# A change to a kernel

A Trainium2 kernel in Tile. Each change is traced through the code before it is run; then its result is given, and at the end why.

## The inputs

From the reference program:

~~~python
D_MODEL = 1024
BATCH = 1
SEQ = 1024
DEPTH = 2
DEC_BATCH = 8
DEC_SEQ = 4
PAST_LEN = 8192
PAGE_SIZE = 128
D_INNER = 2 * D_MODEL
LRU_BLOCK = 128
LRU_HEADS = D_INNER // LRU_BLOCK
LRU_CONV_W = 4
LRU_C = 8.0
CCM_CONV_W = 31
N_LRU = (DEPTH + 1) // 2
N_CCM = DEPTH // 2
RMS_EPS = 1e-6
LN_EPS = 1e-5
kernel_name = 'hawk_conformer_hybrid_step'
_first_inputs = setup_inputs
_narrow_inputs = setup_inputs
~~~

The reference program's inputs, by name, type and shape:

~~~text
x_prompt: float32 [1, 1024, 1024]
x_sample: float32 [8, 4, 1024]
state_lru_conv: float32 [1, 8, 3, 2048]
state_lru_h: float32 [1, 8, 2048]
state_ccm_conv: float32 [1, 8, 30, 2048]
norm_g: float32 [2, 1024]
final_norm_g: float32 [1024]
lru_w_in: float32 [1, 1024, 4096]
lru_conv_w: float32 [1, 4, 2048]
lru_conv_b: float32 [1, 2048]
lru_w_a: float32 [1, 16, 128, 128]
lru_b_a: float32 [1, 2048]
lru_w_i: float32 [1, 16, 128, 128]
lru_b_i: float32 [1, 2048]
lru_lam: float32 [1, 2048]
lru_w_out: float32 [1, 2048, 1024]
ccm_w_in: float32 [1, 1024, 6144]
ccm_b_in: float32 [1, 6144]
ccm_dw_w: float32 [1, 31, 2048]
ccm_dw_b: float32 [1, 2048]
ccm_ln_g: float32 [1, 2048]
ccm_ln_b: float32 [1, 2048]
ccm_w_out: float32 [1, 2048, 1024]
ccm_b_out: float32 [1, 1024]
~~~

## The kernel

This version passes the check below. Lines that stand in the diff are not repeated here, as marked.

~~~python
import numpy as np
import concourse.bacc as bacc
import concourse.bass as bass
import concourse.tile as tile
from concourse import mybir
from concourse.bass_utils import run_bass_kernel_spmd
F = mybir.dt.float32
FR = mybir.dt.float32r
AF = mybir.ActivationFunctionType
OP = mybir.AluOpType
AX = mybir.AxisListType
D = 1024
DI = 2048
NP = 1024
NB, NS = 8, 4
NT = NP + NB * NS
C = 352
NCH = NT // C
KD, KI = D // 128, DI // 128
W0, W1 = 4, 31
SLOT = 1088
NSLOT = 45
# ... lines 23 to 35 stand in the diff
    from contextlib import ExitStack
# ... lines 37 to 45 stand in the diff
            return sl.tile([128, SLOT], dt, tag="s", name=name)[:, :n]
        def small(dt=F, name="g", n=C):
# ... lines 48 to 55 stand in the diff
        def at(t, fn, *a):
            ev.append((t, len(ev), fn, a))
        def flush():
            for _, _, fn, a in sorted(ev, key=lambda e: e[:2]):
                fn(*a)
            ev.clear()
        par = cp.tile([128, PAR], F, name="par")
        ident = cp.tile([128, 128], F, name="ident")
        ones = cp.tile([128, 1], F, name="ones")
        avg = cp.tile([128, 128], F, name="avg")
        c8 = cp.tile([128, 2, KI], F, name="c8")
        st_conv = cp.tile([128, KI, (NB + 1) * (W0 - 1)], F, name="st_conv")
        st_h = cp.tile([128, KI, NB + 1], F, name="st_h")
# ... lines 69 to 75 stand in the diff
        state = {"load": 0, "conv": 0}
# ... lines 77 to 83 stand in the diff
            while state["conv"] <= n and state["conv"] < len(seq):
# ... lines 85 to 98 stand in the diff
            for i, (wh, wl, ah, al) in enumerate(terms):
                pe.matmul(ps, wh, ah, start=(i == 0), stop=False)
                pe.matmul(ps, wh, al, start=False, stop=False)
                pe.matmul(ps, wl, ah, start=False, stop=(i == n - 1))
        def in_terms(w, hn, c):
            h, l = w
# ... lines 105 to 111 stand in the diff
            v, y, u = (sm[:, 12 * (i % 2) + 3 * q:12 * (i % 2) + 3 * q + 3] for q in range(3))
            dve.tensor_scalar(v, st[:, 0:3], 1.0 / dim, eps, op0=OP.mult, op1=OP.add)
            act.activation(u, v, AF.Sqrt)
            dve.reciprocal(y, u)
            dve.tensor_mul(u, y, y)
            dve.tensor_mul(u, u, v)
            dve.tensor_scalar(u, u, -0.5, 1.5, op0=OP.mult, op1=OP.add)
            dve.tensor_mul(y, y, u)
            return y
        def bcast(y, out):
            for s, o in enumerate(SUB):
                pe.transpose(out[:, o:o + 128], y[:, s:s + 1].to_broadcast([128, 128]), ident)
        def sumsq(a, xs, first, add):
            if first:
                act.activation(a, xs, AF.Square)
            else:
                q = small(name="sq")
                act.activation(q, xs, AF.Square)
# ... lines 130 to 213 stand in the diff
                n = NP - c * C
                act.activation(pad[:, 3 + c * C:3 + NP], ps[:, :n], AF.Copy)
                act.activation(sv(pad[:, NP + 3:], 7)[:, :, 3:7], sv(ps[:, n:C], NS), AF.Copy)
        def conv0(s, k):
# ... lines 218 to 224 stand in the diff
                return
            acc = B["acc", s]
            w = P("conv_w", s * W0 + k)
# ... lines 228 to 241 stand in the diff
        def xc_split(s):
            split(("xcs", s), B["xc", s], dve)
        def gate_w(s):
            r = small(name="graw", n=256)
            sp.dma_start(r, wg[s])
            h = small(FR, "gwh", 256)
            l = small(FR, "gwl", 256)
            act.activation(h, r, AF.Copy)
# ... lines 250 to 275 stand in the diff
        def chain(s, q):
# ... lines 277 to 290 stand in the diff
                act.activation(B["q", s], B["q", s], AF.Sqrt)
            elif q == 3:
                b, a = B["q", s], B["a", s]
                dve.tensor_mul(b, b, i)
                h0 = P("h0", s * NB, NB)
                dve.tensor_mul(h0, h0, a[:, smp])
                dve.tensor_add(b[:, smp], b[:, smp], h0)
                dve.memset(a[:, smp], 0.0)
            elif q == 4:
                h = r
                dve.tensor_tensor_scan(h, B["a", s], B["q", s], 0.0, op0=OP.mult, op1=OP.add)
                pool.tensor_copy(st_h[:, s, 0:1], h[:, NP - 1:NP])
                pool.tensor_copy(st_h[:, s, 1:], h[:, NP + NS - 1:NT:NS])
# ... lines 304 to 355 stand in the diff
        def ev_gate(s):
            nonlocal t
# ... lines 358 to 403 stand in the diff
        zn = 0
        for j in range(5, KI):
            order += [("g", j), ("v", j)]
            if (j - 5) % 4 != 3:
                order.append(("z", zn))
                zn += 1
        order += [("z", j) for j in range(zn, KI)]
        seq += [win1[{"g": KI, "v": 0, "z": 2 * KI}[q] + j] for q, j in order]
# ... lines 412 to 424 stand in the diff
            elif q == "v":
                act.activation(o, ps[:, :C], AF.Identity, bias=P("b_in", j))
            else:
                act.activation(o, ps[:, :C], AF.Silu, bias=P("b_in", 2 * KI + j))
                if c == NCH - 1:
# ... lines 430 to 437 stand in the diff
            dve.tensor_mul(s3[:, :, W1 - 1:], sv(v[:, NP:], NS), sv(g[:, NP:], NS))
            dve.tensor_mul(cpad[:, W1 - 1:], v[:, :NP], g[:, :NP])
            act.dma_start(o_cp[j], cpad[:, NP:])
            act.dma_start(o_cs[j].rearrange("p (b t) -> p b t", t=NS), s3[:, :, W1 - 1:])
        M = [0, 4, 6, 8] + [9] * (KI - 4)
        cv = []
# ... lines 444 to 450 stand in the diff
                B["part", j] = p
            else:
                pool.tensor_add(B["part", j], B["part", j], p)
# ... lines 454 to 460 stand in the diff
                y = B.pop(("part", j))
# ... lines 462 to 468 stand in the diff
            dve.scalar_tensor_tensor(o, x, dw(j, k), y, op0=OP.mult, op1=OP.add)
# ... lines 470 to 476 stand in the diff
            pool.tensor_mul(t_.rearrange("p (b t w) -> p b t w", b=NB, t=NS), win, wb)
        def smp_red(j):
            o = B["o", j][:, NP:]
            dve.tensor_reduce(o, B.pop(("st", j)).rearrange("p (n w) -> p n w", w=W1), axis=AX.X, op=OP.add)
            dve.tensor_scalar(o, o, P("dw_b", j), None, op0=OP.add)
        def csum(j):
            if j == 0:
                B["sum", 0] = slot(name="sum", n=NT)
            elif j == 1:
                pool.tensor_add(B["sum", 0], B["o", 0], B["o", 1])
            else:
# ... lines 488 to 494 stand in the diff
                t += UNIT
                at(t, l1_evac, q, j, c)
        ready[0] = t
        wi += 2
        for q, j in order[2:]:
            for c in range(NCH):
                at(t, l1_unit, q, j, wi, c)
                t += UNIT
                at(t, l1_evac, q, j, c)
            wi += 1
# ... lines 505 to 511 stand in the diff
            lead = min(PER, st - ready[j] - 2.0)
            at(ready[j] + 0.6, glu, j)
            for k in range(M[j]):
                at(st - lead + (lead - 2.0) * k / M[j], prod, j, k)
# ... lines 516 to 616 stand in the diff
    v = v.reshape(v.shape[:-1] + (n, 128))
    r = v.ndim
    return v.transpose((r - 1, r - 2) + tuple(range(r - 2))).reshape(128, -1)
def _slabs(w):
    n = w.shape[1] // 128
    return np.ascontiguousarray(w.reshape(KD, 128, n, 128).transpose(2, 1, 0, 3)).reshape(n, 128, D)
def kernel(**a):
    a = {k: np.asarray(v) for k, v in a.items()}
    x = np.concatenate([a["x_prompt"].reshape(NP, D), a["x_sample"].reshape(NB * NS, D)], 0)
    xT = np.ascontiguousarray(x.T).reshape(KD, 128, NT)
    vals = {
        "norm_g": np.concatenate([_cm(a["norm_g"][0]), _cm(a["norm_g"][1])], 1),
        "final_g": _cm(a["final_norm_g"]),
        "conv_w": _cm(a["lru_conv_w"][0]), "conv_b": _cm(a["lru_conv_b"][0]),
        "b_a": _cm(a["lru_b_a"][0]), "b_i": _cm(a["lru_b_i"][0]), "lam": _cm(a["lru_lam"][0]),
        "b_in": _cm(a["ccm_b_in"][0]), "dw_b": _cm(a["ccm_dw_b"][0]),
        "ln_g": _cm(a["ccm_ln_g"][0]), "ln_b": _cm(a["ccm_ln_b"][0]), "b_out": _cm(a["ccm_b_out"][0]),
        "h0": _cm(a["state_lru_h"][0]), "hist0": _cm(a["state_lru_conv"][0]), "dw_w": _cm(a["ccm_dw_w"][0]),
    }
    par = np.ascontiguousarray(np.concatenate([vals[n] for n, _ in _W], 1))
    hist = a["state_ccm_conv"][0]
    wg = np.concatenate([a["lru_w_a"][0], a["lru_w_i"][0]], 2)
# ... lines 639 to 645 stand in the diff
    }
    ins = {k: np.ascontiguousarray(v) for k, v in ins.items()}
    outs = {
        "yT": (KD, 128, NT), "o_lconv": (128, KI * 27), "o_lh": (128, KI * 9),
        "o_cp": (KI, 128, W1 - 1), "o_cs": (KI, 128, NB * NS), "o_ch": (NB, W1 - 1 - NS, DI),
    }
    nc = bacc.Bacc("TRN2", target_bir_lowering=False, num_devices=1)
    args = {k: nc.dram_tensor(k, v.shape, F, kind="ExternalInput").ap() for k, v in ins.items()}
    args.update({k: nc.dram_tensor(k, s, F, kind="ExternalOutput").ap() for k, s in outs.items()})
    with tile.TileContext(nc) as tc:
        build(tc, **args)
    r = run_bass_kernel_spmd(nc, [ins], core_ids=[0]).results[0]
    y = r["yT"].reshape(D, NT).T
    lc = r["o_lconv"].reshape(128, KI, NB + 1, W0 - 1).transpose(2, 3, 1, 0).reshape(NB + 1, W0 - 1, DI)
    lh = r["o_lh"].reshape(128, KI, NB + 1).transpose(2, 1, 0).reshape(NB + 1, DI)
    cpo = r["o_cp"].reshape(DI, W1 - 1).T
    cso = r["o_cs"].reshape(DI, NB, NS).transpose(1, 2, 0)
    ch = r["o_ch"]
    c_ = np.ascontiguousarray
    return (c_(y[:NP]).reshape(1, NP, D), c_(y[NP:]).reshape(NB, NS, D),
            c_(lc[0]).reshape(1, 1, W0 - 1, DI), c_(lh[0]).reshape(1, 1, DI),
            c_(cpo).reshape(1, 1, W1 - 1, DI), c_(lc[1:]).reshape(1, NB, W0 - 1, DI),
            c_(lh[1:]).reshape(1, NB, DI),
            np.concatenate([ch, cso], 1).reshape(1, NB, W1 - 1, DI))
~~~

## The check

Each version is built for the chip and then run in the instruction-level simulator with its race detector on. The run must end, and the outputs must be finite and agree with the reference within bounds. A version can fail by a data race, a semaphore race, a deadlock, NaN or inf, wrong values, a read of memory that it has not written, or a refusal by the build. The simulator fills memory that was never written with NaN and refuses most reads of bytes that still belong to an earlier tile. Tile gives a tile its slot at its first write; tiles of one tag take their slots in the order in which the code first writes them, while other ready work may be reordered; a deadlock over slots is found when the kernel is built.

## Change 1, to the kernel above

~~~diff
--- before.py
+++ after.py
@@ -23,13 +23,18 @@
 SUB = (0, 128, 224)
 RMS_EPS, LN_EPS = 1e-6, 1e-5
 _W = [("norm_g", 2 * KD), ("final_g", KD), ("conv_w", KI * W0), ("conv_b", KI), ("b_a", KI), ("b_i", KI),
-      ("lam", KI), ("b_in", 3 * KI), ("dw_b", KI), ("ln_g", KI), ("ln_b", KI), ("b_out", KD),
-      ("h0", KI * NB), ("hist0", KI * NB * (W0 - 1)), ("dw_w", KI * W1)]
-OFF, PAR = {}, 0
-for _n, _w in _W:
-    OFF[_n] = PAR
-    PAR += _w
-def build(tc, xT, par_d, win0, wg, wout0, win1, wout1, hist1, hist1n,
+      ("lam", KI), ("b_in", 3 * KI), ("dw_b", KI), ("ln_g", KI), ("ln_b", KI), ("b_out", KD)]
+_S = [("h0", KI * NB), ("hist0", KI * NB * (W0 - 1))]
+_L = [("dw_w", KI * W1)]
+def _offsets(parts):
+    off, n = {}, 0
+    for name, w in parts:
+        off[name] = n
+        n += w
+    return off, n
+OFF, PAR = _offsets(_W)
+OFF_S, PAR_S = _offsets(_S)
+def build(tc, xT, par_d, ps_d, pl_d, win0, wg, wout0, win1, wout1, hist1, hist1n,
           yT, o_lconv, o_lh, o_cp, o_cs, o_ch):
     nc = tc.nc
     pe, act, dve, pool, sp = nc.tensor, nc.scalar, nc.vector, nc.gpsimd, nc.sync
@@ -37,9 +42,17 @@
     ctx = ExitStack()
     with ctx:
         cp = ctx.enter_context(tc.tile_pool(name="consts", bufs=1))
-        gp = ctx.enter_context(tc.tile_pool(name="small", bufs=5))
+        gp = ctx.enter_context(tc.tile_pool(name="small", bufs=6))
         sl = ctx.enter_context(tc.tile_pool(name="slots", bufs=NSLOT))
         pp = ctx.enter_context(tc.tile_pool(name="psum", bufs=4, space=bass.MemoryType.PSUM))
+        px = {}
+        def psum_pool(name, bufs):
+            if "ctx" in px:
+                px.pop("ctx").close()
+            px["ctx"] = ExitStack()
+            px["pool"] = px["ctx"].enter_context(tc.tile_pool(
+                name=name, bufs=bufs, space=bass.MemoryType.PSUM, reuse_waits="tile"))
+        psum_pool("aux", 4)
         dr = ctx.enter_context(tc.tile_pool(name="scratch", bufs=1, space=bass.MemoryType.DRAM))
         ctx.enter_context(tc.manual_schedule())
         def slot(dt=F, name="s", n=SLOT):
@@ -48,8 +61,10 @@
             return gp.tile([128, C], dt, tag="g", name=name)[:, :n]
         def bank(name="mm"):
             return pp.tile([128, 512], F, tag="mm", name=name)
-        def bank2(name="cv"):
-            return pp.tile([128, 1024], F, tag="cv", name=name, bufs=2)
+        def aux(name):
+            return px["pool"].tile([128, 512], F, tag="aux", name=name)
+        def bank2(name):
+            return px["pool"].tile([128, 1024], F, tag="cv", name=name)
         def cs(c):
             return slice(c * C, c * C + C)
         ev = []
@@ -69,7 +84,12 @@
         sm = cp.tile([128, 64], F, name="sm")
         x1d = dr.tile([KD, 128, NT], F, name="x1d")
         zd = dr.tile([KI, 128, NT], F, name="zd")
+        lay = {}
         def P(name, i, n=1):
+            if name in OFF_S:
+                return lay[0][:, OFF_S[name] + i:OFF_S[name] + i + n]
+            if name == "dw_w":
+                return lay[1][:, i:i + n]
             return par[:, OFF[name] + i:OFF[name] + i + n]
         seq = []
         raws, hls = {}, {}
@@ -77,7 +97,7 @@
         def w_load(n):
             while state["load"] <= n and state["load"] < len(seq):
                 i = state["load"]
-                raws[i] = slot(name="wraw", n=1024)
+                raws[i] = slot(name=f"wraw{i}_", n=1024)
                 sp.dma_start(raws[i], seq[i])
                 state["load"] += 1
         def w_conv(n, split=False):
@@ -85,14 +105,14 @@
                 i = state["conv"]
                 w_load(i)
                 r = raws.pop(i)
-                h, l = slot(FR, "wh", 1024), slot(FR, "wl", 1024)
+                h, l = slot(FR, f"wh{i}_", 1024), slot(FR, f"wl{i}_", 1024)
                 act.activation(h, r, AF.Copy)
                 (dve if split else pool).tensor_sub(l, r, h.bitcast(F))
                 hls[i] = (h, l)
                 state["conv"] += 1
         def w_use(n, ahead=1):
             w_conv(n + ahead)
-            w_load(n + ahead + 2)
+            w_load(n + ahead + 1)
             return hls[n]
         def mm(ps, terms):
             n = len(terms)
@@ -105,7 +125,7 @@
             return [(h[:, k * 128:k * 128 + 128], l[:, k * 128:k * 128 + 128],
                      hn[k][0][:, cs(c)], hn[k][1][:, cs(c)]) for k in range(KD)]
         def rstd(accs, dim, eps, i):
-            st = bank("st")
+            st = aux("st")
             for s, o in enumerate(SUB):
                 for q, a in enumerate(accs):
                     pe.matmul(st[:, s:s + 1], a[:, o:o + 128], ones, start=(q == 0), stop=(q == len(accs) - 1))
@@ -130,84 +150,94 @@
                 add.tensor_add(a, a, q)
         x1 = []
         hn0, hn1 = [], []
-        w_in0 = lambda s: win0[s]
-        for s in range(KI):
-            if s == KI - 1:
-                seq += [win0[s], win0[KI + s], wout0[6, 0], wout0[6, 1], wout0[7, 0], wout0[7, 1]]
-            elif s == KI - 2:
-                seq += [win0[s], win0[KI + s]]
-            else:
-                seq += [win0[s], win0[KI + s]]
-                if s >= 2:
-                    seq.append(wout0[s // 2 - 1, s % 2])
+        seq += [win0[0], win0[KI], win0[1], win0[KI + 1]]
+        for s in range(2, KI - 1):
+            seq += [win0[s], win0[KI + s]]
+            if s == 3:
+                seq += [wout0[0, 0], wout0[0, 1]]
+            elif 4 <= s < KI - 2:
+                seq.append(wout0[s // 2 - 1, s % 2])
+        seq += [win0[KI - 1], wout0[6, 0], win0[2 * KI - 1], wout0[6, 1], wout0[7, 0], wout0[7, 1]]
         n0 = len(seq)
         x1.extend(slot(name=f"x1_{k}", n=NT) for k in range(KD))
+        pool.dma_start(par, par_d)
         for c in range(NCH):
             for k in range(KD):
-                (sp if k % 2 == 0 else act).dma_start(x1[k][:, cs(c)], xT[k][:, cs(c)])
+                sp.dma_start(x1[k][:, cs(c)], xT[k][:, cs(c)])
+            if c < 2:
+                w_load(2 * c + 1)
             if c == 0:
-                pool.dma_start(par, par_d)
-                w_load(0)
+                lay[0] = cp.tile([128, KI * W1 + KI], F, tag="lay", name="lay0")
+        pool.dma_start(lay[0][:, :PAR_S], ps_d)
         pool.memset(ones, 1.0)
         pool.memset(avg, 1.0 / DI)
-        ii = sm[:, 60:61]
         pool.memset(ident, 0.0)
         pool.affine_select(ident, ident, pattern=[[-1, 128]], compare_op=OP.not_equal, fill=1.0,
                            base=0, channel_multiplier=1)
-        w_load(1)
         hn0.extend((slot(FR, "hh", NT), slot(FR, "hl", NT)) for _ in range(KD))
-        def rms_sum(acc, c, k, add):
-            sumsq(acc, x1[k][:, cs(c)], k == 0, add)
-        def hn_make(hn, g0, c, k, pb, low):
-            h, l = hn[k][0][:, cs(c)], hn[k][1][:, cs(c)]
-            tmp = small(name="hn")
-            dve.scalar_tensor_tensor(tmp, x1[k][:, cs(c)], P("norm_g", g0 + k), pb[:, :C], op0=OP.mult, op1=OP.mult)
-            act.activation(h, tmp, AF.Copy)
-            low.tensor_sub(l, tmp, h.bitcast(F))
-        for c in range(NCH):
-            acc = small(name="acc")
+        B = {}
+        def rms_sum(c, i, add, k=None):
+            if i < 2:
+                B["acc", c, i] = small(name="acc")
+            sumsq(B["acc", c, i % 2], x1[i if k is None else k][:, cs(c)], i < 2, add)
+        def rms_stat(c):
+            y = rstd([B.pop(("acc", c, 0)), B.pop(("acc", c, 1))], D, RMS_EPS, c)
+            B["pb", c] = aux("pb")
+            bcast(y, B["pb", c])
+        def hn_mul(c, k, g0):
+            t_ = B["hn", c, k] = small(name="hn")
+            dve.scalar_tensor_tensor(t_, x1[k][:, cs(c)], P("norm_g", g0 + k), B["pb", c][:, :C],
+                                     op0=OP.mult, op1=OP.mult)
+        def hn_high(hn, c, k):
+            act.activation(hn[k][0][:, cs(c)], B["hn", c, k], AF.Copy)
+        def hn_low(hn, c, k, eng):
+            eng.tensor_sub(hn[k][1][:, cs(c)], B.pop(("hn", c, k)), hn[k][0][:, cs(c)].bitcast(F))
+        def ev_hn(t_, hn, c, g0, step):
             for k in range(KD):
-                rms_sum(acc, c, k, dve)
-            y = rstd([acc], D, RMS_EPS, c)
-            pb = bank("pb")
-            bcast(y, pb)
+                at(t_ + step * k, hn_mul, c, k, g0)
+                at(t_ + step * k + 0.5, hn_high, hn, c, k)
+                at(t_ + step * k + 2 * step + 0.1, hn_low, hn, c, k, dve if k % 2 else pool)
+        for c, b in enumerate((3.0, 13.0, 23.0)):
             for k in range(KD):
-                hn_make(hn0, 0, c, k, pb, dve if k % 2 else pool)
+                at(b + 0.45 * k, rms_sum, c, k, dve)
+            at(b + 5.0, rms_stat, c)
             if c == 0:
-                w_conv(0, True)
-        lam, nlam = P("lam", 0, KI), sm[:, 24:24 + KI]
-        lt = slot(name="lt", n=8 * KI)
-        L_ = [lt[:, q * KI:q * KI + KI] for q in range(8)]
-        act.activation(L_[0], lam, AF.Abs)
-        act.activation(L_[1], L_[0], AF.Sigmoid, scale=-1.0)
-        dve.tensor_scalar(L_[2], L_[1], -1.0, 2.0, op0=OP.mult, op1=OP.add)
-        dve.reciprocal(L_[3], L_[2])
-        dve.tensor_mul(L_[4], L_[1], L_[3])
-        dve.tensor_mul(L_[5], L_[4], L_[4])
-        dve.tensor_scalar(L_[6], L_[5], 2.0 / 17, 2.0 / 15, op0=OP.mult, op1=OP.add)
-        for q in range(6, -1, -1):
-            dve.tensor_mul(L_[6], L_[6], L_[5])
-            dve.tensor_scalar(L_[6], L_[6], 2.0 / (2 * q + 1), None, op0=OP.add)
-        dve.tensor_mul(L_[6], L_[6], L_[4])
-        dve.tensor_scalar(L_[7], lam, -1.0, 0.0, op0=OP.mult, op1=OP.max)
-        dve.tensor_add(L_[6], L_[6], L_[7])
-        dve.tensor_scalar(c8[:, 0], L_[6], 8.0, None, op0=OP.mult)
-        dve.tensor_scalar(c8[:, 1], L_[6], -8.0, None, op0=OP.mult)
-        B = {}
+                at(b + 5.1, w_conv, 0, True)
+                at(b + 9.0, w_conv, 1, True)
+            ev_hn(b + 7.2, hn0, c, 0, 0.6)
+        def softplus():
+            lam = P("lam", 0, KI)
+            lt = small(name="lt")
+            L_ = [lt[:, q * KI:q * KI + KI] for q in range(8)]
+            act.activation(L_[0], lam, AF.Abs)
+            act.activation(L_[1], L_[0], AF.Sigmoid, scale=-1.0)
+            dve.tensor_scalar(L_[2], L_[1], -1.0, 2.0, op0=OP.mult, op1=OP.add)
+            dve.reciprocal(L_[3], L_[2])
+            dve.tensor_mul(L_[4], L_[1], L_[3])
+            dve.tensor_mul(L_[5], L_[4], L_[4])
+            dve.tensor_scalar(L_[6], L_[5], 2.0 / 17, 2.0 / 15, op0=OP.mult, op1=OP.add)
+            for q in range(6, -1, -1):
+                dve.tensor_mul(L_[6], L_[6], L_[5])
+                dve.tensor_scalar(L_[6], L_[6], 2.0 / (2 * q + 1), None, op0=OP.add)
+            dve.tensor_mul(L_[6], L_[6], L_[4])
+            dve.tensor_scalar(L_[7], lam, -1.0, 0.0, op0=OP.mult, op1=OP.max)
+            dve.tensor_add(L_[6], L_[6], L_[7])
+            dve.tensor_scalar(c8[:, 0], L_[6], 8.0, None, op0=OP.mult)
+            dve.tensor_scalar(c8[:, 1], L_[6], -8.0, None, op0=OP.mult)
         def sv(ap, n):
             return ap.rearrange("p (b t) -> p b t", t=n)
         def xb_unit(s, wi, c):
+            w_ = w_use(wi)
             if c == 0:
-                B["pad", s] = slot(name="pad", n=NP + 3 + NB * 7)
+                B["pad", s] = slot(name=f"pad{s}", n=NP + 3 + NB * 7)
                 pad = B["pad", s]
                 pool.memset(pad[:, 0:3], 0.0)
                 pool.tensor_copy(sv(pad[:, NP + 3:], 7)[:, :, 0:3], sv(P("hist0", s * NB * 3, NB * 3), 3))
-                B["w"] = w_use(wi)
-            ps = bank()
-            mm(ps[:, :C], in_terms(B["w"], hn0, c))
-            B["ps", s, c] = ps
+            ps = bank(f"xp{s}_{c}_")
+            mm(ps[:, :C], in_terms(w_, hn0, c))
+            B["ps", "x", s, c] = ps
         def xb_evac(s, c):
-            pad, ps = B["pad", s], B.pop(("ps", s, c))
+            pad, ps = B["pad", s], B.pop(("ps", "x", s, c))
             if c < NCH - 1:
                 act.activation(pad[:, 3 + c * C:3 + c * C + C], ps[:, :C], AF.Copy)
             else:
@@ -218,7 +248,7 @@
             pad = B["pad", s]
             n = NP + 3 + NB * 7 - 3
             if k == 0:
-                acc = B["acc", s] = slot(name="acc", n=n)
+                acc = B["acc", s] = slot(name=f"acc{s}", n=n)
                 act.activation(acc, pad[:, 0:n], AF.Identity, scale=P("conv_w", s * W0), bias=P("conv_b", s))
                 pool.tensor_copy(st_conv[:, s, 0:3], pad[:, NP:NP + 3])
                 pool.tensor_copy(sv(st_conv[:, s, 3:], 3), sv(pad[:, NP + 3:], 7)[:, :, 4:7])
@@ -228,14 +258,14 @@
             if k < W0 - 1:
                 dve.scalar_tensor_tensor(acc, pad[:, k:k + n], w, acc, op0=OP.mult, op1=OP.add)
                 return
-            xc = B["xc", s] = slot(name="xc", n=NT)
+            xc = B["xc", s] = slot(name=f"xc{s}", n=NT)
             dve.scalar_tensor_tensor(xc[:, :NP], pad[:, 3:NP + 3], w, acc[:, :NP], op0=OP.mult, op1=OP.add)
             a4 = bass.AP(tensor=acc.tensor, offset=acc.offset + NP + 3, ap=[acc.ap[0], [7, NB], [1, NS]])
             dve.scalar_tensor_tensor(sv(xc[:, NP:], NS), sv(pad[:, NP + 3:], 7)[:, :, 3:7], w, a4,
                                      op0=OP.mult, op1=OP.add)
             del B["pad", s], B["acc", s]
         def split(key, src, lo):
-            h, l = slot(FR, "H", NT), slot(FR, "L", NT)
+            h, l = slot(FR, f"{key[0]}h{key[1]}", NT), slot(FR, f"{key[0]}l{key[1]}", NT)
             act.activation(h, src, AF.Copy)
             lo.tensor_sub(l, src, h.bitcast(F))
             B[key] = (h, l)
@@ -250,26 +280,22 @@
             pool.tensor_sub(l, r, h.bitcast(F))
             B["gw", s] = (h, l)
         def z_unit(s, wi, c):
+            ps = bank(f"zp{s}_{c}_")
+            mm(ps[:, :C], in_terms(w_use(wi), hn0, c))
+            B["ps", "z", s, c] = ps
+        def z_evac(s, c):
+            ps = B.pop(("ps", "z", s, c))
             if c == 0:
-                B["w"] = w_use(wi)
-            ps = bank()
-            mm(ps[:, :C], in_terms(B["w"], hn0, c))
-            B["ps", s, c] = ps
-        def z_evac(s, c):
-            ps = B.pop(("ps", s, c))
-            if c == 0:
-                B["zs", s] = slot(name="zs", n=NT)
+                B["zs", s] = slot(name=f"zs{s}", n=NT)
             act.activation(B["zs", s][:, cs(c)], ps[:, :C], AF.Silu)
         def gate_unit(s, u):
             g, c = divmod(u, NCH)
             h, l = B["gw", s]
             xh, xl = B["xcs", s]
-            if u % 2 == 0:
-                B["gps"] = bank2("gps")
-            ps = B["gps"][:, (u % 2) * 512:(u % 2) * 512 + C]
+            ps = aux(f"gp{s}_{u}_")[:, :C]
             mm(ps, [(h[:, g * 128:g * 128 + 128], l[:, g * 128:g * 128 + 128], xh[:, cs(c)], xl[:, cs(c)])])
             if c == 0:
-                B["ri"[g], s] = slot(name="ri"[g], n=NT)
+                B["ri"[g], s] = slot(name=f"{'ri'[g]}{s}", n=NT)
             act.activation(B["ri"[g], s][:, cs(c)], ps, AF.Sigmoid, bias=P("b_a" if g == 0 else "b_i", s))
             if u == 2 * NCH - 1:
                 del B["gw", s], B["xcs", s]
@@ -277,14 +303,14 @@
             r, i = B["r", s], B["i", s]
             smp = slice(NP, NT, NS)
             if q == 0:
-                a = B["a", s] = slot(name="a", n=NT)
+                a = B["a", s] = slot(name=f"a{s}", n=NT)
                 act.activation(a, r, AF.Exp, scale=c8[:, 1, s:s + 1])
                 act.activation(r, r, AF.Tanh, scale=c8[:, 0, s:s + 1])
             elif q == 1:
                 dve.tensor_mul(i, i, B["xc", s])
                 del B["xc", s]
                 a = B["a", s]
-                t = B["q", s] = slot(name="q", n=NT)
+                t = B["q", s] = slot(name=f"q{s}", n=NT)
                 dve.tensor_mul(t, a, a)
                 dve.scalar_tensor_tensor(t, t, 1.0, r, op0=OP.add, op1=OP.mult)
             elif q == 2:
@@ -304,52 +330,63 @@
                 del B["a", s], B["q", s]
             elif q == 5:
                 z = B["zs", s]
-                dve.tensor_mul(z, z, r)
-            else:
-                split(("gs", s), B["zs", s], pool)
+                if s < KI - 1:
+                    dve.tensor_mul(z, z, r)
+                    return
+                h, l = B["gs", s] = (slot(FR, f"gsh{s}", NT), slot(FR, f"gsl{s}", NT))
+                for c in range(NCH):
+                    dve.tensor_mul(z[:, cs(c)], z[:, cs(c)], r[:, cs(c)])
+                    act.activation(h[:, cs(c)], z[:, cs(c)], AF.Copy)
+                for c in range(NCH):
+                    dve.tensor_sub(l[:, cs(c)], z[:, cs(c)], h[:, cs(c)].bitcast(F))
+            else:
+                if s < KI - 1:
+                    split(("gs", s), B["zs", s], pool)
                 del B["zs", s], B["r", s], B["i", s]
-        def out_unit(p, wi, hf, ob, c):
-            h, l = w_use(wi, 0 if p == 7 and hf == 1 else 1)
-            ps = bank()
+        def out_unit(ws, k, c):
+            ps = bank(f"op{ws[0][0]}_{k}_{c}_")
             terms = []
-            for kk in range(2):
-                o = kk * 512 + ob * 128
-                gh, gl = B["gs", 2 * p + kk]
-                terms.append((h[:, o:o + 128], l[:, o:o + 128], gh[:, cs(c)], gl[:, cs(c)]))
+            for p, wi in ws:
+                h, l = hls[wi]
+                for kk in range(2):
+                    o = kk * 512 + k % 4 * 128
+                    gh, gl = B["gs", 2 * p + kk]
+                    terms.append((h[:, o:o + 128], l[:, o:o + 128], gh[:, cs(c)], gl[:, cs(c)]))
             mm(ps[:, :C], terms)
-            k = hf * 4 + ob
             B["ps", "o", k, c] = ps
         def out_evac(k, c):
             ps = B.pop(("ps", "o", k, c))
             dve.tensor_add(x1[k][:, cs(c)], ps[:, :C], x1[k][:, cs(c)])
-        UNIT = 3.6
-        t = 0.0
+        UNIT = 3.585
+        t = 12.0
         wi = 0
-        tg = {}
-        gate_w(0)
-        def ev_xb(s):
-            nonlocal t, wi
-            for c in range(NCH):
-                at(t, xb_unit, s, wi, c)
-                t += UNIT
-                at(t, xb_evac, s, c)
-            wi += 1
+        def ev_in(f, g, s, c):
+            nonlocal t
+            at(t, f, s, wi, c)
+            t += UNIT
+            at(t, g, s, c)
+        def ev_conv(s):
             for k in range(W0):
                 at(t + 0.3 + 1.25 * k, conv0, s, k)
             at(t + 5.4, xc_split, s)
+            at(t + 6, gate_w, s)
+        def ev_xb(s):
+            nonlocal wi
+            for c in range(NCH):
+                ev_in(xb_unit, xb_evac, s, c)
+            wi += 1
+            ev_conv(s)
         def ev_z(s):
-            nonlocal t, wi
-            at(t + 3, gate_w, s + 1) if s + 1 < KI else None
+            nonlocal wi
             for c in range(NCH):
-                at(t, z_unit, s, wi, c)
-                t += UNIT
-                at(t, z_evac, s, c)
+                ev_in(z_unit, z_evac, s, c)
             wi += 1
         def ev_out(p, hf):
             nonlocal t, wi
+            at(t, w_use, wi)
             for ob in range(4):
                 for c in range(NCH):
-                    at(t, out_unit, p, wi, hf, ob, c)
+                    at(t, out_unit, [(p, wi)], hf * 4 + ob, c)
                     t += UNIT / 4
                     at(t, out_evac, hf * 4 + ob, c)
             wi += 1
@@ -358,46 +395,64 @@
             for u in range(2 * NCH):
                 at(t, gate_unit, s, u)
                 t += 0.45
-            for q, d in enumerate((0.5, 1.6, 4.8, 6.6, 7.2, 8.4, 9.8)):
+            ds_ = (0.5, 1.6, 4.8, 6.6, 7.2, 8.4, 9.8) if s < KI - 1 else (0.5, 1.6, 4.8, 6.6, 7.2, 10.9, 11.0)
+            for q, d in enumerate(ds_):
                 at(t + d, chain, s, q)
-        for s in range(KI):
+        for c in range(NCH):
+            if c < NCH - 1:
+                for n, (f, g) in enumerate(((xb_unit, xb_evac), (z_unit, z_evac)) * 2):
+                    wi = n
+                    ev_in(f, g, n // 2, c)
+            else:
+                for n, f, g in ((0, xb_unit, xb_evac), (2, xb_unit, xb_evac), (1, z_unit, z_evac),
+                                (3, z_unit, z_evac)):
+                    wi = n
+                    ev_in(f, g, n // 2, c)
+                    if n % 2 == 0:
+                        ev_conv(n // 2)
+        at(t, softplus)
+        wi = 4
+        ev_xb(2)
+        ev_gate(0)
+        ev_z(2)
+        ev_gate(1)
+        ev_xb(3)
+        ev_gate(2)
+        ev_z(3)
+        ev_out(0, 0)
+        ev_out(0, 1)
+        ev_gate(3)
+        for s in range(4, KI - 1):
             ev_xb(s)
             ev_z(s)
-            if 2 <= s < KI - 2:
+            if s < KI - 2:
                 ev_out(s // 2 - 1, s % 2)
             ev_gate(s)
+        ev_xb(KI - 1)
         ev_out(6, 0)
-        ev_out(6, 1)
-        def rms1(c):
-            B["acc", c] = small(name="acc")
-        def rms1_sum(c, k):
-            rms_sum(B["acc", c], c, k, pool)
-        def rms1_stat(c):
-            B["y", c] = rstd([B["acc", c]], D, RMS_EPS, c)
-            B["pb", c] = bank("pb")
-            bcast(B["y", c], B["pb", c])
-        def rms1_hn(c, k):
-            if c == 0 and k == 0:
-                hn1.extend((slot(FR, "hh", NT), slot(FR, "hl", NT)) for _ in range(KD))
-            hn_make(hn1, KD, c, k, B["pb", c], pool if k % 2 else dve)
-            if c == NCH - 1:
-                sp.dma_start(x1d[k], x1[k])
-                if k == KD - 1:
-                    x1.clear()
-                    for q in [q for q in B if q[0] in ("acc", "pb", "y")]:
-                        del B[q]
-        wi0 = wi
+        ev_gate(KI - 1)
+        ev_z(KI - 1)
+        for q in range(3):
+            at(t - 9 + 3 * q, w_conv, wi + q)
+        t += 2.0
+        def new_hn1():
+            hn1.extend((slot(FR, "hh", NT), slot(FR, "hl", NT)) for _ in range(KD))
+        def spill_x1(k):
+            sp.dma_start(x1d[k], x1[k])
         for c in range(NCH):
-            at(t, rms1, c)
-            for k in range(KD):
-                at(t, out_unit, 7, wi0 + k // 4, k // 4, k % 4, c)
-                t += UNIT / 4
+            for i in range(KD):
+                k = (i + 4) % KD
+                at(t, out_unit, [(6, wi), (7, wi + 1)] if k >= 4 else [(7, wi + 2)], k, c)
+                t += UNIT / 2 if k >= 4 else UNIT / 4
                 at(t, out_evac, k, c)
-                at(t + 0.5, rms1_sum, c, k)
-            at(t + 2.5, rms1_stat, c)
-            for k in range(KD):
-                at(t + 5.5 + 0.9 * k, rms1_hn, c, k)
-        wi += 2
+                at(t + 0.4, rms_sum, c, i, dve if i % 2 else pool, k)
+            at(t + 1.5, rms_stat, c)
+            if c == 0:
+                at(t + 3, new_hn1)
+            ev_hn(t + 4, hn1, c, KD, 0.75)
+        for k in range(KD):
+            at(t + 12, spill_x1, k)
+        wi += 3
         assert wi == n0
         order = []
         order += [(q, j) for j in range(5) for q in "gv"]
@@ -412,13 +467,13 @@
         for g in range(4):
             seq += [wout1[g, o] for o in range(4)]
         def l1_unit(q, j, wi, c):
-            ps = bank()
+            ps = bank(f"{q}p{j}_{c}_")
             mm(ps[:, :C], in_terms(w_use(wi), hn1, c))
             B["ps", q, j, c] = ps
         def l1_evac(q, j, c):
             ps = B.pop(("ps", q, j, c))
             if c == 0 and (q, j) not in B:
-                B[q, j] = slot(name=q, n=NT)
+                B[q, j] = slot(name=f"{q}{j}", n=NT)
             o = B[q, j][:, cs(c)]
             if q == "g":
                 act.activation(o, ps[:, :C], AF.Sigmoid, bias=P("b_in", KI + j))
@@ -430,8 +485,8 @@
                     sp.dma_start(zd[j], B.pop((q, j)))
         def glu(j):
             v, g = B.pop(("v", j)), B.pop(("g", j))
-            cpad = B["c", j] = slot(name="cpad", n=NP + W1 - 1)
-            spad = B["s", j] = small(name="spad", n=272)
+            cpad = B["c", j] = slot(name=f"cpad{j}", n=NP + W1 - 1)
+            spad = B["s", j] = small(name=f"spad{j}", n=272)
             s3 = sv(spad, W1 - 1 + NS)
             sp.dma_start(s3[:, :, 0:W1 - 1], sv(hist1[j], W1 - 1))
             dve.memset(cpad[:, 0:W1 - 1], 0.0)
@@ -444,7 +499,7 @@
         def dw(j, k, n=1):
             return P("dw_w", j * W1 + k, n)
         def prod(j, k):
-            p = slot(name="prod", n=NP)
+            p = slot(name=f"prod{j}_{k}", n=NP)
             act.activation(p, B["c", j][:, k:k + NP], AF.Identity, scale=dw(j, k),
                            bias=P("dw_b", j) if k == 0 else 0.0)
             if k == 0:
@@ -454,7 +509,7 @@
         def tap(j, k):
             x = B["c", j][:, k:k + NP]
             if k == M[j]:
-                B["cps", j] = bank2()
+                B["cps", j] = bank2(f"cv{j}_")
                 if k == 0:
                     dve.tensor_scalar(B["cps", j], x, dw(j, k), P("dw_b", j), op0=OP.mult, op1=OP.add)
                     return
@@ -462,7 +517,7 @@
             else:
                 y = B["cps", j]
             if k == W1 - 1:
-                B["o", j] = slot(name="co", n=NT)
+                B["o", j] = slot(name=f"co{j}", n=NT)
                 o = B["o", j][:, :NP]
             else:
                 o = B["cps", j]
@@ -470,7 +525,7 @@
             if k == W1 - 1:
                 del B["cps", j], B["c", j]
         def smp_mul(j):
-            t_ = B["st", j] = slot(name="smp", n=NB * NS * W1)
+            t_ = B["st", j] = slot(name=f"smp{j}", n=NB * NS * W1)
             s_, w = B.pop(("s", j)), dw(j, 0, W1)
             win = bass.AP(tensor=s_.tensor, offset=s_.offset, ap=[s_.ap[0], [W1 - 1 + NS, NB], [1, NS], [1, W1]])
             wb = bass.AP(tensor=w.tensor, offset=w.offset, ap=[w.ap[0], [0, NB], [0, NS], [1, W1]])
@@ -488,7 +543,14 @@
                 pool.tensor_add(B["sum", 0], B["sum", 0], B["o", j])
         t1 = t
         ready = {}
-        SL = 3 * UNIT
+        def l1_begin():
+            lay[1] = cp.tile([128, KI * W1 + KI], F, tag="lay", name="lay1")
+            sp.dma_start(lay[1][:, :KI * W1], pl_d)
+            sp.dma_start(o_lconv, st_conv.rearrange("p a b -> p (a b)"))
+            sp.dma_start(o_lh, st_h.rearrange("p a b -> p (a b)"))
+        at(t1 + 4, l1_begin)
+        at(t1 + 20, psum_pool, "conv", 2)
+        at(t1 + 200, lambda: sp.dma_start(o_ch, hist1n))
         for c in range(NCH):
             for n, (q, j) in enumerate(order[:2]):
                 at(t, l1_unit, q, j, wi + n, c)
@@ -505,7 +567,7 @@
             if q == "v":
                 ready[j] = t
         t_in = t
-        PER = 29.0
+        PER = 30.0
         S = t1 + 24.0
         for j in range(KI):
             st = max(S + PER * j, ready[j] + 2.0)
@@ -516,101 +578,156 @@
             at(st + 1.0, smp_mul, j)
             n = W1 - M[j]
             for k in range(M[j], W1):
-                at(st + 2 * PER * (k - M[j]) / n, tap, j, k)
-            at(st + 2 * PER - 0.01, smp_red, j)
-            at(st + 2 * PER + 0.5, csum, j)
-        flush_L1 = True
-        def finish():
-            pb = [None] * NCH
-            A = bank2("pbA")
-            Bk = bank2("pbB")
-            pb = [A[:, 0:C], A[:, 512:512 + C], Bk[:, 0:C]]
-            o = [B["o", j] for j in range(KI)]
-            nhl = {}
-            x2 = []
-            def stats(c):
-                mu = Bk[:, 512:512 + C] if c < 2 else bank("mu")[:, :C]
-                pe.matmul(mu, avg, B["sum", 0][:, cs(c)], start=True, stop=True)
-                accs = [small(name="acc"), small(name="acc")]
-                for j in range(KI):
-                    d = o[j][:, cs(c)]
-                    dve.tensor_sub(d, d, mu)
-                    sumsq(accs[j % 2], d, j < 2, pool if j % 2 else dve)
-                y = rstd(accs, DI, LN_EPS, c)
-                bcast(y, pb[c])
-            def make_n(j, c):
-                if j not in nhl:
-                    nhl[j] = (slot(FR, "nh", NT), slot(FR, "nl", NT))
-                if j < 4:
-                    if j % 3 == 0:
-                        B["zr"] = slot(name="zr", n=NT)
-                    z = B["zr"][:, cs(j % 3)]
-                    sp.dma_start(z, zd[j][:, cs(c)])
-                else:
+                f = 2.0 * (k - M[j]) / n
+                at(st + PER * (f if j < KI - 1 or f < 1 else 1 + (f - 1) * 0.55), tap, j, k)
+            at(st + PER * (2 if j < KI - 1 else 1.55) - 0.01, smp_red, j)
+            if j < KI - 1:
+                at(st + 2 * PER + 0.5, csum, j)
+        wb = n0 + 3 * KI
+        x2, nhl = [], {}
+        def mu(c):
+            m = B["mu", c] = aux("mu")
+            pe.matmul(m[:, :C], avg, B["sum", 0][:, cs(c)], start=True, stop=False)
+            pe.matmul(m[:, :C], avg, B["o", KI - 1][:, cs(c)], start=False, stop=True)
+        def center(c, j):
+            d = B["o", j][:, cs(c)]
+            dve.tensor_sub(d, d, B["mu", c][:, :C])
+        def ln_sum(c, j, add):
+            if j < 2:
+                B["acc", c, j] = small(name="acc")
+            sumsq(B["acc", c, j % 2], B["o", j][:, cs(c)], j < 2, add)
+        def ln_stat(c):
+            del B["mu", c]
+            y = rstd([B.pop(("acc", c, 0)), B.pop(("acc", c, 1))], DI, LN_EPS, c)
+            B["pb", c] = aux("pb")
+            bcast(y, B["pb", c])
+        def n_place(j, c):
+            if j >= 4:
+                if c == 0:
+                    nhl[j] = (slot(FR, f"nh{j}", NT), slot(FR, f"nl{j}", NT))
+                return tuple(q[:, cs(c)] for q in nhl[j])
+            if j == 0:
+                for q in range(3):
+                    nhl[-1 - c, q] = slot(FR, f"n{c}_", NT)
+            return tuple(nhl[-1 - c, q // 3][:, cs(q % 3)] for q in (2 * j, 2 * j + 1))
+        def n_at(j, c):
+            return nhl["at", j, c]
+        def n_zload(j, c):
+            if j < 4:
+                if j == 0:
+                    B["zr", 0] = slot(name="zr", n=NT)
+                z = B["zr", 0][:, cs(j)] if j < 3 else small(name="zr")
+                sp.dma_start(z, zd[j][:, cs(c)])
+            else:
+                z = B["zr", j] = slot(name="zr", n=NT)
+                sp.dma_start(z, zd[j])
+            B["z", j, c] = z
+        def n_zat(j, c):
+            return B.pop(("z", j, c)) if j < 4 else B["zr", j][:, cs(c)]
+        def n_mul(j, c):
+            d = B["o", j][:, cs(c)]
+            dve.tensor_mul(d, d, B["pb", c][:, :C])
+        def n_silu(j, c):
+            d = B["o", j][:, cs(c)]
+            act.activation(d, d, AF.Silu, scale=P("ln_g", j), bias=P("ln_b", j))
+        def n_gate(j, c):
+            d = B["o", j][:, cs(c)]
+            dve.tensor_mul(d, d, n_zat(j, c))
+        def n_high(j, c):
+            nhl["at", j, c] = n_place(j, c)
+            act.activation(nhl["at", j, c][0], B["o", j][:, cs(c)], AF.Copy)
+        def n_low(j, c, eng):
+            h, l = nhl["at", j, c]
+            eng.tensor_sub(l, B["o", j][:, cs(c)], h.bitcast(F))
+        def ev_n(t_, j, c, step=1.3):
+            at(t_, n_mul, j, c)
+            at(t_ + 0.5, n_silu, j, c)
+            at(t_ + step + 0.2, n_gate, j, c)
+            at(t_ + step + 0.7, n_high, j, c)
+            at(t_ + 2 * step + 0.4, n_low, j, c, dve if j % 2 else pool)
+        def x2_load(ob, c):
+            if c == 0:
+                x2.append(slot(name=f"x2_{ob}", n=NT))
+            sp.dma_start(x2[ob][:, cs(c)], x1d[ob][:, cs(c)])
+        def y_unit(g, ob, c, w):
+            h, l = hls[w]
+            ps = B["ps", "y", ob, c] = bank(f"yp{g}_{ob}_{c}_")
+            terms = []
+            for kk in range(4):
+                f = kk * 256 + ob % 2 * 128
+                nh, nl = nhl["at", 4 * g + kk, c]
+                terms.append((h[:, f:f + 128], l[:, f:f + 128], nh, nl))
+            mm(ps[:, :C], terms)
+        def y_evac(g, ob, c):
+            ps, x = B.pop(("ps", "y", ob, c)), x2[ob][:, cs(c)]
+            if g == 0:
+                dve.scalar_tensor_tensor(x, ps[:, :C], P("b_out", ob), x, op0=OP.add, op1=OP.add)
+            else:
+                dve.tensor_add(x, ps[:, :C], x)
+        def y_sum(c, ob, add):
+            if ob < 2:
+                B["acc", c, ob] = small(name="acc")
+            sumsq(B["acc", c, ob % 2], x2[ob][:, cs(c)], ob < 2, add)
+        def y_out(c, ob):
+            x = x2[ob][:, cs(c)]
+            dve.scalar_tensor_tensor(x, x, P("final_g", ob), B["pb", c][:, :C], op0=OP.mult, op1=OP.mult)
+            (sp if ob % 2 else act).dma_start(yT[ob][:, cs(c)], x)
+        E = S + PER * (KI - 1 + 1.56)
+        at(E, psum_pool, "fin", 4)
+        YU = UNIT / 2
+        t = max(t_in, E + 19.5)
+        for c in range(NCH):
+            b = E + (0.2, 14.6, 29.0)[c]
+            at(b, mu, c)
+            for j in range(KI):
+                at(b + 0.8 + 0.45 * j, center, c, j)
+                at(b + 1.4 + 0.45 * j, ln_sum, c, j, dve if c == 0 and j % 2 else pool)
+            at(b + 10.0, ln_stat, c)
+            for j in range(4):
+                at(b + 4, n_zload, j, c)
+                ev_n(b + 12.0 + 1.3 * j, j, c)
+            for ob in range(KD):
+                at(t_in + 0.01 + 0.01 * ob + 10 * c, x2_load, ob, c)
+            for ob in range(KD):
+                if c == 0 and ob % 2 == 0:
+                    at(t - 3.0, w_conv, wb + ob // 2)
+                at(t, y_unit, 0, ob, c, wb + ob // 2)
+                t += YU
+                at(t, y_evac, 0, ob, c)
+        for g in range(1, 4):
+            for kk in range(4):
+                j = 4 * g + kk
+                for c in range(NCH):
+                    q = t - (43.0 if g > 1 else 20.0) + (10.0 if g > 1 else 4.5) * kk
                     if c == 0:
-                        B["zr"] = slot(name="zr", n=NT)
-                        sp.dma_start(B["zr"], zd[j])
-                    z = B["zr"][:, cs(c)]
-                h, l = (q[:, cs(c)] for q in nhl[j])
-                d = o[j][:, cs(c)]
-                dve.tensor_mul(d, d, pb[c])
-                act.activation(d, d, AF.Silu, scale=P("ln_g", j), bias=P("ln_b", j))
-                dve.tensor_mul(d, d, z)
-                act.activation(h, d, AF.Copy)
-                (dve if j % 2 else pool).tensor_sub(l, d, h.bitcast(F))
-            def unit(g, ob, c, w):
-                h, l = w
-                ps = bank()
-                terms = []
-                for kk in range(4):
-                    f = kk * 256 + ob % 2 * 128
-                    nh, nl = nhl[4 * g + kk]
-                    terms.append((h[:, f:f + 128], l[:, f:f + 128], nh[:, cs(c)], nl[:, cs(c)]))
-                mm(ps[:, :C], terms)
-                x = x2[ob][:, cs(c)]
-                if g == 0:
-                    dve.scalar_tensor_tensor(x, ps[:, :C], P("b_out", ob), x, op0=OP.add, op1=OP.add)
-                else:
-                    dve.tensor_add(x, ps[:, :C], x)
-            wb = n0 + 48
+                        at(q - 4, n_zload, j, 0)
+                    ev_n(q + 1.3 * c, j, c)
+            if g < 3:
+                for ob in range(KD):
+                    w = wb + 4 * g + ob // 2
+                    if ob % 2 == 0:
+                        at(t, w_use, w)
+                    for c in range(NCH):
+                        at(t, y_unit, g, ob, c, w)
+                        t += YU
+                        at(t, y_evac, g, ob, c)
+        for c in range(NCH):
             for ob in range(KD):
-                x2.append(slot(name="x2", n=NT))
-                sp.dma_start(x2[ob], x1d[ob])
-            for c in range(NCH):
-                stats(c)
-                for j in range(4):
-                    make_n(j, c)
-                if c == 0:
-                    ws = [w_use(wb + q, 0) for q in range(4)]
-                for ob in range(KD):
-                    unit(0, ob, c, ws[ob // 2])
-            for g in range(1, 4):
-                for kk in range(4):
-                    for c in range(NCH):
-                        make_n(4 * g + kk, c)
-                if g < 3:
-                    for ob in range(KD):
-                        w = w_use(wb + 4 * g + ob // 2)
-                        for c in range(NCH):
-                            unit(g, ob, c, w)
-            ws = [w_use(wb + 12 + q, 0) for q in range(4)]
-            for c in range(NCH):
-                acc = small(name="acc")
-                for ob in range(KD):
-                    unit(3, ob, c, ws[ob // 2])
-                    sumsq(acc, x2[ob][:, cs(c)], ob == 0, pool if c < 2 else dve)
-                y = rstd([acc], D, RMS_EPS, c)
-                pbk = bank("pbk")
-                bcast(y, pbk)
-                for ob in range(KD):
-                    x = x2[ob][:, cs(c)]
-                    dve.scalar_tensor_tensor(x, x, P("final_g", ob), pbk[:, :C], op0=OP.mult, op1=OP.mult)
-                    (sp if ob % 2 else act).dma_start(yT[ob][:, cs(c)], x)
+                if c == 0 and ob % 2 == 0:
+                    at(t - 3, w_conv, wb + 12 + ob // 2)
+                at(t, y_unit, 3, ob, c, wb + 12 + ob // 2)
+                t += YU
+                at(t, y_evac, 3, ob, c)
+                at(t + 0.5, y_sum, c, ob, pool if c < 2 and ob % 2 else dve)
+            def stat(c):
+                y = rstd([B.pop(("acc", c, 0)), B.pop(("acc", c, 1))], D, RMS_EPS, c)
+                B["pb", c] = aux("pb")
+                bcast(y, B["pb", c])
+            at(t + 1.8, stat, c)
+            for ob in range(KD):
+                at(t + 4.0 + 0.5 * ob, y_out, c, ob)
         flush()
-        sp.dma_start(o_lconv, st_conv.rearrange("p a b -> p (a b)"))
-        sp.dma_start(o_lh, st_h.rearrange("p a b -> p (a b)"))
-        sp.dma_start(o_ch, hist1n)
-        finish()
+        px.pop("ctx").close()
 def _cm(v):
     v = np.asarray(v)
     n = v.shape[-1] // 128
@@ -639,7 +756,9 @@
     wo0 = a["lru_w_out"][0].reshape(8, 2, 128, 2, 512).transpose(0, 3, 2, 1, 4).reshape(8, 2, 128, 1024)
     wo1 = a["ccm_w_out"][0].reshape(4, 4, 128, 4, 256).transpose(0, 3, 2, 1, 4).reshape(4, 4, 128, 1024)
     ins = {
-        "xT": xT, "par_d": par, "win0": _slabs(a["lru_w_in"][0]), "wg": wg, "wout0": wo0,
+        "xT": xT, "par_d": par,
+        "ps_d": np.concatenate([vals[n] for n, _ in _S], 1), "pl_d": vals["dw_w"],
+        "win0": _slabs(a["lru_w_in"][0]), "wg": wg, "wout0": wo0,
         "win1": _slabs(a["ccm_w_in"][0]), "wout1": wo1,
         "hist1": _cm(hist).reshape(128, KI, NB * (W1 - 1)).transpose(1, 0, 2),
         "hist1n": hist[:, NS:, :],
~~~

### Trace

1. The diff, in order.
   - `_W` is split into `_W`, `_S` and `_L`; `build` gains `ps_d` and `pl_d`.
   - Tag "g" goes from 5 to 6 buffers. `psum_pool` opens a replaceable PSUM pool with tags "aux" and "cv". `bank("st")` becomes `aux("st")`.
   - `P` reads `lay[0]` or `lay[1]`, two tiles of tag "lay" with one buffer.
   - `w_use` loads one slab less ahead.
   - The layer 0 `seq` is reordered, and the rms, hn and softplus work becomes timed events.
   - `xb_unit` and `z_unit` get `w_use` on each call. `out_unit` takes a list of (p, wi) pairs.
   - The first 12 units, the last out units, the layer 1 start, the conv pool, the LN and output phase, and the host inputs are rewritten.

2. Parameters. `OFF_S` gives h0 at 0 and hist0 at 128; `PAR_S` is 128 + 384 = 512. The tile `lay0` has 16·31 + 16 = 512 columns, and `pool.dma_start(lay[0][:, :PAR_S], ps_d)` writes all of them before the flush. The host concatenates `_S` in that order. `lay1` receives 496 columns, and the highest `dw_w` read is 15·31 + 31 = 496. Closed.

3. Does `lay1` overwrite `lay0` too soon, or come too late? `l1_begin` runs at t1 + 4. The last `h0` read is chain 3 of s = 15, more than 40 units of time earlier. The first `dw_w` read is tap(0, 0) at t1 + 24. Tile orders the shared slot, so this holds.

4. Space. `par` shrinks from 1264 to 256 columns and `lay` adds 512, which is 1984 B less. The sixth small buffer adds 352·4 = 1408 B. The total falls.

5. PSUM. "mm" holds 4 banks and "aux" holds 4, which makes 8. At t1 + 20 the pool becomes two tiles of 4 KiB, again 4 banks. Is an aux tile read after that? The last `hn_mul` of c = 2 is at t1 + 4 + 0.75·7 = t1 + 9.25. No tile is left in use. At E = S + 30·16.56 the last tap of j = 15 is at S + 450 + 30·1.5 = S + 495, before E = S + 496.8. Conv tiles: j + 2 starts at S + 30(j + 2), after the last tap of j at S + 30j + 60·(n − 1)/n, so two suffice.

6. Small tiles, 6 buffers. During the first hn work, c = 0 multiplies at 10.2 + 0.6k and lowers 1.3 later, so at most 3 hn tiles live. `rms_sum` of c = 1 adds two acc tiles and one sq. The sum is 6, just the limit. At the end of layer 0 the step is 0.75 and the low part comes 1.6 after: 3 + 2 + 1 = 6 again. With softplus, gw0 and gw1 hold 4 and `lt` one. Program order always contains the releasing read before the waiting write. Closed.

7. Slots, 45. During the first block: x1 8, hn0 16, hls 0 to 4 take 10, raw 5 takes 1, pads 2, zs 2, together 39. Around t = 72: 24, weights 5 (`hl5`, `hl6`, `raw7`), zs 3, xc1 and xc2, xcs1 and xcs2 4, r0, i0, a0, q0 4, which is 42. Both lie below 45. Later phases drop z and chain tiles at the same rate; no count above 45 shows in the points worked.

8. Weight indices, first trips. `seq` starts win0[0], win0[16], win0[1], win0[17]; the block uses n = 0, 2 for xb and 1, 3 for z with s = n // 2. These agree. Then s = 2 takes 4, 5; s = 3 takes 6, 7; wout0[0, 0] and wout0[0, 1] are 8, 9, matching `ev_out(0, 0)` and `ev_out(0, 1)`. A middle trip, s = 4: 10, 11, then wout0[1, 0] at 12, matching `ev_out(1, 0)`. s = 14 has two slabs and no out unit. Agreement so far.

9. Weight indices, last trip. The code ends layer 0 with `seq += [win0[KI - 1], wout0[6, 0], win0[2 * KI - 1], wout0[6, 1], wout0[7, 0], wout0[7, 1]]`. Events are `ev_xb(15)`, `ev_out(6, 0)`, `ev_gate(15)`, `ev_z(15)`, which consume the first three. `wi += 3` with `assert wi == n0` fixes wi = n0 − 3. So wi is wout0[6, 1], wi + 1 is wout0[7, 0], wi + 2 is wout0[7, 1].

10. Which halves do the units need? `wo0` is `reshape(8, 2, 128, 2, 512).transpose(0, 3, 2, 1, 4)`, so the second index picks output columns 0–511 or 512–1023. `ev_out` confirms it: half hf feeds `hf * 4 + ob`. The new call is `[(6, wi), (7, wi + 1)] if k >= 4 else [(7, wi + 2)]`. For k = 4, the first trip (i = 0), the terms are wout0[6, 1], which is right, and wout0[7, 0], which is columns 0–127 in place of 512–639. For k = 0 (i = 4) the term is wout0[7, 1], columns 512–639 in place of 0–127. The removed code used `wi0 + k // 4`, giving wout0[7, 0] for k < 4. Could `out_unit` undo this? It takes `hls[wi]` and the offset `kk * 512 + k % 4 * 128`, with no other half index. Nothing undoes it: the products of channels 1792 to 2047 land in the wrong half of the model dimension, for all k and all three c.

11. Are those slabs at least ready? `at(t - 9 + 3 * q, w_conv, wi + q)` converts all three before the units, so finite data is multiplied. The result goes through `out_evac` into x1, then hn1 and `x1d`, and so into yT and the layer 1 states.

12. The LN tail, briefly. `mu` adds `B["sum", 0]` (j ≤ 14, last csum at S + 480.5) and `B["o", 15]` in one accumulation pair with start then stop, which gives the full mean. For j < 4, c = 0..2, `n_place` packs six pieces into two slots of three `cs` ranges of 352 columns, and `n_zload` uses a small tile for j = 3. Two wout1 slabs per call of `w_conv(wb + ob // 2)` index 0 to 3. Consistent.

13. Weighing. No cycle over slots, small tiles or banks shows in the counted points, and the moved parameters are written before they are read. The exchange of the two halves of wout0[7] is certain on every schedule, raises no error, and changes an eighth of the inner channels in the first layer's output projection. The forecast is finite but wrong outputs.

Verdict before the run: it gives wrong values (chance of passing: 3 in 100).

### Result

The version read memory that it had not written, or went out of bounds.

~~~text
RuntimeError: Attempt to read data for sbuf tensor hl_136 (id: 30) accessed memory that's uninitialized
~~~

## Trying a fix

The message names a read of unwritten SBUF bytes in a tile called `hl`, the low half of a normalised input; 136 and id 30 are tile numbers. `flush` emits events by time. For c = 0, `ev_hn(b + 7.2, hn0, c, 0, 0.6)` with b = 3.0 puts `hn_low` of k at 11.5 + 0.6k, but `t = 12.0` puts `xb_unit(0, 0, 0)` at 12.0. It reads all eight k: k = 0 is written, k = 1 has its high half (11.3), but its low half comes at 12.1, and k = 7 at 15.7. Tile draws no dependency from a read to a write issued later. The added `t = 12.0` set this off. The first unit must follow 15.7; moving `t` keeps the staggered normalisation unchanged. Separately, step 10's swapped halves of wout0[7] need mending in `seq`.

~~~diff
--- before.py
+++ after.py
@@ -158,5 +158,5 @@
             elif 4 <= s < KI - 2:
                 seq.append(wout0[s // 2 - 1, s % 2])
-        seq += [win0[KI - 1], wout0[6, 0], win0[2 * KI - 1], wout0[6, 1], wout0[7, 0], wout0[7, 1]]
+        seq += [win0[KI - 1], wout0[6, 0], win0[2 * KI - 1], wout0[6, 1], wout0[7, 1], wout0[7, 0]]
         n0 = len(seq)
         x1.extend(slot(name=f"x1_{k}", n=NT) for k in range(KD))
@@ -359,5 +359,5 @@
             dve.tensor_add(x1[k][:, cs(c)], ps[:, :C], x1[k][:, cs(c)])
         UNIT = 3.585
-        t = 12.0
+        t = 16.0
         wi = 0
         def ev_in(f, g, s, c):
~~~

The first unit at 16.0 follows the last low half at 15.7. Units of c = 1 and c = 2 start at 30.34 and 44.68, after 25.7 and 35.7. The `seq` swap gives k >= 4 columns 512 to 1023 of wout0[7], and k < 4 the others. Both edits leave tile counts alone; the build already accepted slots and banks. The replaced PSUM pools and the rewritten tail have not yet run, so a hidden race or value fault remains possible. Chance of passing: 83 in 100.

The patched version passed the check.

The run confirms that both edits together pass the check; it tested neither alone, so the `seq` swap rests on the code, and the patched version was not run on a chip. Moving `t` cures the unwritten read by issuing the writes first, so that each matmul that reads them is ordered after them. Exchanging `wi + 1` and `wi + 2` in the `out_unit` call would mend the halves too.

## Why change 1 failed

Tile does not make a read wait for a write issued later: here `flush` issues events in order of time, and the message shows the read of bytes not yet written. Before the change, the loop over `hn_make` was issued directly, ahead of any flushed event, and that protected the read. By the failing program order a chip would also multiply bytes not yet produced, so it would be harmed (not run).

The trace in hindsight. No step compared the first unit with the writes it needs. Step 6 came nearest: it used "c = 0 multiplies at 10.2 + 0.6k and lowers 1.3 later", but only to count small tiles. Step 8 ran the first trips for weight indices alone, and step 11 assumed "finite data". Setting the end of the last low part beside `t = 12.0` would have shown the fault.

Step 13 forecast "finite but wrong outputs" from the exchange of halves alone; the unwritten read is certain too and comes at the first unit of layer 0. Step 12 also slipped in "Two wout1 slabs per call": each of those `w_conv` calls converts at most one slab, which serves two values of `ob`; the indices 0 to 3 are right. Its "packs six pieces into two slots" is false as well: for each c, `n_place` takes three slots and places eight pieces in them, a high and a low part for each of four j. Steps 9 and 10 named a genuine second fault all the same. The patched version removes it by exchanging the last two entries of `seq` for layer 0. No run shows that fault's effect by itself.

To carry over. When instructions are issued as events sorted by time, compare, chunk by chunk, the time of each write that a consumer needs with the time of that consumer; at equal times the order of the `at` calls decides.
